# A change to a kernel

A Trainium2 kernel in raw Bass. Each change is traced through the code before it is run; then its result is given, and at the end why.

## The inputs

From the reference program:

~~~python
D_MODEL = 2048
BATCH = 1
SEQ = 512
DEPTH = 1
DEC_BATCH = 1
DEC_SEQ = 64
PAST_LEN = 128
CHUNK = 64
N_BRANCH = 3
BRANCH_W = 1024
POOL_WINDOWS = (2, 4, 8, 16)
N_POOL_GROUPS = 4
POOL_GROUP_W = BRANCH_W // N_POOL_GROUPS
POOL_STATE = 15
SB_HEADS = 8
SB_HEAD_DIM = BRANCH_W // SB_HEADS
SB_Q_BLOCK = 128
ML_HEADS = 4
ML_HEAD_DIM = BRANCH_W // ML_HEADS
F_BIAS_INIT = 3.0
RMS_EPS = 1e-6
NEG_BIG = -1e30
OFF_POOL = 0
OFF_SB_Q = OFF_POOL + BRANCH_W
OFF_SB_K = OFF_SB_Q + BRANCH_W
OFF_SB_V = OFF_SB_K + BRANCH_W
OFF_ML_Q = OFF_SB_V + BRANCH_W
OFF_ML_K = OFF_ML_Q + BRANCH_W
OFF_ML_V = OFF_ML_K + BRANCH_W
OFF_ML_O = OFF_ML_V + BRANCH_W
OFF_ML_I = OFF_ML_O + BRANCH_W
OFF_ML_F = OFF_ML_I + ML_HEADS
OFF_Z = OFF_ML_F + ML_HEADS
OFF_GATE = OFF_Z + N_BRANCH * BRANCH_W
IN_COLS = OFF_GATE + N_BRANCH * D_MODEL
kernel_name = "hybrid_pool_stickbreak_mlstm_stream_step"
_drawn_inputs = setup_inputs
def setup_inputs(seed: int = 0) -> dict:
    key = jax.random.key(seed)
    ks = jax.random.split(key, 20)
    nrm = jax.random.normal
    f32 = jnp.float32
    x_prompt = nrm(ks[0], (BATCH, SEQ, D_MODEL), f32)
    x_sample = nrm(ks[1], (DEC_BATCH, DEC_SEQ, D_MODEL), f32)
    cache_sb_k = nrm(ks[2], (DEPTH, DEC_BATCH, PAST_LEN, SB_HEADS, SB_HEAD_DIM), f32)
    cache_sb_v = nrm(ks[3], (DEPTH, DEC_BATCH, PAST_LEN, SB_HEADS, SB_HEAD_DIM), f32)
    state_pool = nrm(ks[4], (DEPTH, DEC_BATCH, POOL_STATE, BRANCH_W), f32)
    state_ml_c = 0.1 * nrm(ks[5], (DEPTH, DEC_BATCH, ML_HEADS, ML_HEAD_DIM, ML_HEAD_DIM), f32)
    state_ml_n = 0.1 * nrm(ks[6], (DEPTH, DEC_BATCH, ML_HEADS, ML_HEAD_DIM), f32)
    state_ml_m = 0.5 * nrm(ks[7], (DEPTH, DEC_BATCH, ML_HEADS), f32)
    g_pre = 1.0 + 0.05 * nrm(ks[8], (DEPTH, D_MODEL), f32)
    w_in = nrm(ks[9], (DEPTH, D_MODEL, IN_COLS), f32) * (D_MODEL ** -0.5)
    b_if = jnp.stack([0.1 * nrm(ks[10], (DEPTH, ML_HEADS), f32),
                      F_BIAS_INIT + 0.1 * nrm(ks[11], (DEPTH, ML_HEADS), f32)], axis=1)
    w_pool = nrm(ks[12], (DEPTH, N_POOL_GROUPS, POOL_GROUP_W, POOL_GROUP_W), f32) * (POOL_GROUP_W ** -0.5)
    pool_scale = 1.0 + 0.1 * nrm(ks[13], (DEPTH, BRANCH_W), f32)
    ml_hnorm = 1.0 + 0.05 * nrm(ks[14], (DEPTH, BRANCH_W), f32)
    w_branch = nrm(ks[15], (DEPTH, N_BRANCH, BRANCH_W, D_MODEL), f32) * (BRANCH_W ** -0.5)
    w_out = nrm(ks[16], (DEPTH, D_MODEL, D_MODEL), f32) * (D_MODEL ** -0.5)
    g_post = 1.0 + 0.05 * nrm(ks[17], (DEPTH, D_MODEL), f32)
    return {"x_prompt": x_prompt, "x_sample": x_sample,
            "cache_sb_k": cache_sb_k, "cache_sb_v": cache_sb_v, "state_pool": state_pool,
            "state_ml_c": state_ml_c, "state_ml_n": state_ml_n, "state_ml_m": state_ml_m,
            "g_pre": g_pre, "w_in": w_in, "b_if": b_if, "w_pool": w_pool, "pool_scale": pool_scale,
            "ml_hnorm": ml_hnorm, "w_branch": w_branch, "w_out": w_out, "g_post": g_post}
def setup_inputs(seed=0):
    import zlib
    import numpy as np
    out = dict(_drawn_inputs(seed))
    spreads = {}
    factors = {'cache_sb_k': 2.772, 'state_ml_n': 48.375, 'state_ml_m': 3.163, 'ml_hnorm': 3.575}
    for name, (base, spread) in spreads.items():
        noise = np.random.default_rng([zlib.crc32(name.encode()), seed]).standard_normal(out[name].shape)
        drawn = base * np.exp(spread * noise) if base else spread * noise
        out[name] = jnp.asarray(drawn.astype(out[name].dtype))
    for name, factor in factors.items():
        out[name] = (out[name] * factor).astype(out[name].dtype)
    return out
~~~

## The kernel

This version passes the check below. Parts that the changes do not touch are left out, as marked.

~~~python
import concourse.bass as bass
from concourse import mybir
from contextlib import ExitStack
F32 = mybir.dt.float32
F32R = mybir.dt.float32r
ALU = mybir.AluOpType
ACT = mybir.ActivationFunctionType
AXX = mybir.AxisListType.X
P = 128
D = 2048
KD = D // P
W = 1024
KW = W // P
TP, TS = 512, 64
T = TP + TS
TH = T // 2
PAST = 128
SBH, DH = 8, 128
MLH, MDH = 4, 256
MC = MDH // P
PG = 4
WINDOWS = (2, 4, 8, 16)
PST = 15
EPS = 1e-6
NBR = 3
OFF_POOL = 0
OFF_MI = 8 * W
OFF_Z = OFF_MI + 2 * MLH
OFF_G = OFF_Z + NBR * W
NT = TP // P
NB = NT + 1
UW = 2 * (PST + 1) + T
HK = 8
ROWS = 2 * MLH
IF_LO = 32
PAIRS = 68
IF_PAIR = 19
POOL_PAIRS = 16
MIX_W = (PST + 1 + T - TH, TH)
A11, A12, S1, S2, S4, S3, A22 = range(7)
RING_A = 3
ZT_SQ, ZT_SK, ZT_MQ, ZT_MK, ZT_MV, ZT_MO, ZT_ZSB, ZT_ZML, ZT_G = 0, 8, 16, 24, 32, 40, 48, 56, 64
ZT = 112
SQ, SK, SV, MQ, MK, MV, MO, ZSB, ZML, G0, G1, G2 = range(12)
GROUP_COLUMN = [W, 2 * W, 3 * W, 4 * W, 5 * W, 6 * W, 7 * W, OFF_Z + W, OFF_Z + 2 * W, OFF_G, OFF_G + D, OFF_G + 2 * D]
GROUP_TILE = [ZT_SQ, ZT_SK, None, ZT_MQ, ZT_MK, ZT_MV, ZT_MO, ZT_ZSB, ZT_ZML, ZT_G, ZT_G + KD, ZT_G + 2 * KD]
# ... lines 47 to 60 stand in the diff
SB_SEGS = [(0, 0), (1, 0), (0, 1), (1, 1)] + [(h, s) for h in range(2, H_SB - 2) for s in range(2)] + [(14, 0), (15, 0), (14, 1), (15, 1)]
SB_FIRST = 7
SB_SLOTS = [[1, 1, 1, 1]] * 3 + [[1, 1, 1, 0]] * 3
ML_SEGS = ([(16, 1), (17, 1)] + [(h, s) for h in range(H_SB + 2, H_ML - 2) for s in range(2)]
           + [(30, 0), (31, 0), (30, 1), (31, 1)])
ML_SLOTS = [[2, 1, 1, 2, 1, 1], [2, 1, 1, 2, 1, 1], [2, 1, 1, 1, 1, 1], [2, 1, 1, 2, 1, 0]]
SB_BLOCKS = [(0, 0, 512, 0), (1, 512, 384, 128), (3, 896, 128, 384), (2, 1024, 256, 256),
             ("past", 1280, 64, TP), (4, 1344, 64, TP)]
SB_W = 1408
SB_QUERIES = [(3, 0, 512), (2, 512, 384), (0, 896, 128), (1, 1024, 256)]
SB_PAST, SB_NEW = 1280, 1408
# ... lines 72 to 77 stand in the diff
SB_DIAGONAL = [(col + w - P, P) for _, col, w in SB_QUERIES] + [(SB_NEW, TS)]
SB_NEVER = -1.0e9
ML_MASKED = [(0, 0, 128), (512, 128, 128), (896, 256, 256), (1280, 512, 64)]
MASK_KEYS = [0, 1, 3, 2, 4]
MASK_W = 576
TOKEN0 = [0, 128, 256, 384, T - P]
Y_BLOCKS = [(0, P), (P, 64), (P + 64, P), (2 * P + 64, P), (3 * P + 64, P)]
Y_PART0, Y_PART0_W = (0, 1), P + 64
Y_WHOLE = (4, 2, 3)
Y_FULL = KD - 2
OUT_PAIRS = Y_FULL // 2
OUT_FIRST = 7 * PAIRS - 8
OUT_LAST = 7 * OUT_PAIRS - 1
SPILLED = (OUT_PAIRS - 1) * 2 * P
S4_READY, S3_READY, A22_READY, A21_READY = [2 * HK + j for j in range(1, 5)]
Y_STORES = [(0, 0, D), (1, 0, D // 2), (1, D // 2, D // 2), (4, 0, D), (2, 0, D // 2), (2, D // 2, D // 2),
            (3, 0, D // 2), (3, D // 2, D // 4), (3, 3 * D // 4, D // 4)]
N_OUT_SLICE = (153440 - 147456) // (4 * TH)
EM_MAX = 45.0
DEN_MIN = 1e-14
VECTORS = 4
GATE_LOADS = 10
class At:
    def __init__(self, base, i=0, per=0):
        self.base, self.i, self.per = base, i, per
    def __add__(self, n):
        return At(self.base + n, self.i, self.per)
    def times(self, m, plus=0):
        return At(self.base * m + plus, self.i, self.per * m)
    def half(self):
        assert self.per % 2 == 0
        return At(self.base // 2, self.i, self.per // 2)
    def value(self, plus=0):
        return self.i * self.per + (self.base + plus)
class Steps:
    def __init__(self, eng, sem):
        self.eng, self.sem, self.base, self.i, self.per, self.k = eng, sem, 0, 0, 0, 0
    def begin(self, i, per):
        self.i, self.per, self.k = i, per, 0
    def end(self, times):
        assert self.k == self.per, (self.k, self.per)
        self.base += self.per * times
    def link(self, ins):
        self.k += 1
        ins.then_inc(self.sem, 1)
        self.eng.wait_ge(self.sem, self.i * self.per + (self.base + self.k))
def x_segments(m):
    return [[(0, 0, 0, P)], [(0, P, 0, P)], [(0, 2 * P, 0, TH - 2 * P), (1, 0, TH - 2 * P, P)],
            [(1, 3 * P - TH, 0, P)], [(1, TP - TH, 0, TS)]][m]
X_BY_VECTOR = [(0, 0), (0, 1), (1, 0), (1, 1), (2, 0, 0), (2, 1, 0), (0, 2), (0, 3), (2, 0, 1), (2, 1, 1),
               (2, 2, 0), (2, 3, 0), (2, 2, 1), (2, 3, 1), (3, 0), (3, 1), (4, 0), (4, 1), (4, 2), (4, 3)]
X_BY_SCALAR = [(1, 2), (1, 3), (3, 2), (3, 3)]
def is_pool(p):
    return p < POOL_PAIRS and p % 4 < 2
def spill_of(p):
    return p - 8 if p >= POOL_PAIRS - 2 else 2 * (p // 4) + p % 4 - 2
def column_of(p):
    if is_pool(p):
        return (OFF_Z if p % 4 else OFF_POOL) + 2 * P * (p // 4)
    group, j = SPILLS[spill_of(p)]
    return GROUP_COLUMN[group] + 2 * P * j
def kind_of(p):
    if is_pool(p):
        return "Z" if p % 4 else "U"
    group, _ = SPILLS[spill_of(p)]
    return "turned" if group in TURNED else "silu" if group in (ZSB, ZML) else "plain" if group < MO else "sigmoid"
def before(p, kind):
    return len([q for q in range(p) if kind_of(q) == kind])
def tokens_stored(n):
    return 16 * TURN_DMAS * n
def product_at(p, j=0):
    if isinstance(p, int):
        p = At(p)
    if p.per == 0 and p.base < 3:
        return At(((), (None, None, None, 0, 1, 2, 3), (None, 4, None, 5, 6, 7, 8))[p.base][j])
    return p.times(7, (-12 if p.base < IF_PAIR else -9) + j)
def ring(n):
    return (n.base + 2) % RING_A
EARLY = [(0, 0), (0, 2), (1, 0), (1, 2), (2, 0), (2, 2), (0, 3), (0, 4), (0, 5), (0, 6), (1, 1)]
def parts_done(n):
# ... lines 158 to 161 left out
def sb_segs(i, step):
    at = SB_FIRST + sum(sum(x) for x in SB_SLOTS[:i - 2]) + sum(SB_SLOTS[i - 2][:step])
    return SB_SEGS[at:at + SB_SLOTS[i - 2][step]]
def sb_halves(i, *steps):
    return [h for step in steps for h, s in sb_segs(i, step) if s == 1]
# ... lines 167 to 188 left out
def only_turned(p):
    return not is_pool(p) and SPILLS[spill_of(p)][0] == SV
# ... lines 191 to 194 left out
def hybrid_layer(nc, x_prompt, x_sample, cache_sb_k, cache_sb_v, state_pool, state_ml_c, state_ml_n,
# ... lines 196 to 232 left out
    with ctx:
# ... lines 234 to 370 left out
        M = ctx.enter_context(nc.psum_tensor("M", [P, 4 * 512], F32))
# ... lines 372 to 460 left out
        g_ready, ghi_ready, glo_ready, g_stored = sem("g_ready"), sem("ghi_ready"), sem("glo_ready"), sem("g_stored")
# ... lines 462 to 492 left out
        def _(sp):
            def first(p, col):
# ... lines 495 to 499 left out
                sp.dma_start(raw_11(p), w_in_v[:, 0:HK, bass.ds(col, P)]).then_inc(wa_loaded[s], 16)
                sp.dma_start(raw_21(p), w_in_v[:, HK:KD, bass.ds(col, P)]).then_inc(wa_loaded[s + 1], 16)
            def second(p, col):
# ... lines 503 to 509 left out
                sp.dma_start(raw_12(p), w_in_v[:, 0:HK, bass.ds(col + P, P)]).then_inc(wa_loaded[2], 16)
                sp.dma_start(raw_22(p), w_in_v[:, HK:KD, bass.ds(col + P, P)]).then_inc(wa_loaded[3], 16)
# ... lines 512 to 519 left out
            def gate_weights():
                sp.wait_ge(g_stored, 32 * PG)
# ... lines 522 to 580 left out
            def head_gate(i):
                if i >= 2:
                    sp.wait_ge(glo_ready, PG + i - 1)
# ... lines 584 to 594 left out
            sp.wait_ge(wpool_done, PG + 1)
# ... lines 596 to 602 left out
            sp.wait_ge(g_stored, 32 * PG)
# ... lines 604 to 670 left out
            def ml_z(i):
                sp.wait_ge(glo_ready, PG + SBH + MC * i)
# ... lines 673 to 683 left out
            sp.wait_ge(g_stored, 32 * (PG + 4))
# ... lines 685 to 688 left out
            sp.wait_ge(g_stored, 32 * (PG + SB_STORED))
# ... lines 690 to 698 left out
            for i in range(MLH):
# ... lines 700 to 716 left out
                else:
                    sp.wait_ge(gt_free, 2)
                    sp.wait_ge(g_stored, 32 * (PG + SB_STORED + 4))
                    gated(2, 0)
                merge_gate(h + 6)
                if not more:
                    sp.wait_ge(wb_used, H_ML)
                    sp.wait_ge(g_stored, 32 * (PG + SB_STORED + ML_STORED))
# ... lines 725 to 730 left out
            def out_first(q):
                if q == 0:
                    sp.wait_ge(glo_ready, PG + SBH + MC * MLH)
# ... lines 734 to 790 left out
        def _(pe):
# ... lines 792 to 892 left out
            def gate_products():
                n = product_at(IF_PAIR) + (-3)
                pe.wait_ge(g_ready, PG)
                pe.wait_ge(urow_copied, PG + 1)
# ... lines 897 to 920 left out
                    if 1 in hooks:
                        hooks[1]()
                    pe.wait_ge(c22_done, p.value())
                    product(n + 1, prev, A22, False).then_inc(wa_used, 1)
                    pe.wait_ge(c11_done, p.value())
                    product(n + 2, bank_d, A12, True, made.get(A12)).then_inc(wa_used, 1)
                if 3 in hooks:
                    hooks[3]()
                if p.base > 1:
                    pe.wait_ge(c12_done, p.value())
                    product(product_at(p, 3), bank_c, S1, True).then_inc(wa_used, 1)
                pe.wait_ge(s1_ready, p.value(1))
                product(product_at(p, 4), a, S2, False, made.get(S2)).then_inc(wa_used, 1)
                pe.wait_ge(s5_ready, p.value(1))
                product(product_at(p, 5), bank_c, S4, False, made.get(S4)).then_inc(wa_used, 1)
                pe.wait_ge(s2_ready, p.value(1))
                product(product_at(p, 6), a, S3, False, made.get(S3)).then_inc(wa_used, 1)
            def spool_columns():
                pe.wait_ge(spool_loaded, 16)
                pe.wait_ge(c12_done, 1)
                transposes([(M[:, 16 * j:16 * j + PST], spool[0:PST, j * P:(j + 1) * P]) for j in range(KW)]
                           ).then_inc(sptr_done, 1)
            def last_rows(g):
                def go():
                    pe.wait_ge(c21_done, 4 * g + 1)
                    pe.wait_ge(urow_copied, g + 1)
                    pe.wait_ge(g_ready, g)
                    transposes([(M[0:PST, 1536 + P * (2 * c + s):1536 + P * (2 * c + s + 1)], zs0[:, c, o:o + PST])
                                for c in range(2) for s, o in enumerate((1 + TP, UW - PST))]).then_inc(urtr_done, 1)
                return go
            def mix(g):
                def go():
                    pe.wait_ge(pooled_ready, g + 1)
                    if g == 0:
                        pe.wait_ge(c11_done, 3)
                        pe.wait_ge(c21_done, 3)
                    pe.wait_ge(wp_loaded, 16 * (g + 1))
                    pe.wait_ge(g_ready, g)
                    pe.wait_ge(urow_copied, g + 2)
                    for c in range(2):
                        for part, a in enumerate((PST + 1, PST + 1 + MIX_W[0])):
                            for k in range(2):
                                i = nc.tensor.matmul(mixed(c, part), wp[:, k, c * P:(c + 1) * P], pa[:, k, a:a + MIX_W[part]],
                                                     start=k == 0, stop=k == 1)
                    i.then_inc(wpool_done, 1)
                return go
            for p in range(1, PAIRS):
                hooks = {}
                if p == 1:
                    hooks[3] = spool_columns
                if p < POOL_PAIRS and p % 4 == 2:
                    hooks[1] = last_rows(p // 4)
                if p < POOL_PAIRS and p % 4 == 3:
                    hooks[3] = mix(p // 4)
                if p == IF_PAIR:
                    gate_products()
                if p == IF_PAIR + 2:
                    pe.wait_ge(if_read, 2)
                pair_products(At(p), hooks)
            def seg(h, s):
                if s == 0:
                    pe.wait_ge(wb_lo_ready, h + 1)
                    if h == 0:
                        pe.wait_ge(c12_done, PAIRS)
                    elif h == 1:
                        pe.wait_ge(c21_done, PAIRS)
                    else:
                        pe.wait_ge(psum_read, h - 1)
                if h % KD == 0:
                    pe.wait_ge(gt_loaded[s], 32 * (h // KD + 1))
                direct = {H_SB: PG + SBH, H_ML: PG + SBH + MC * MLH}
                slot, out = h % RING_B, pair(At(h))
                for k in range(4 * s, 4 * s + 4):
                    if h in direct and k >= KW - 2:
                        pe.wait_ge(glo_ready, direct[h] - (KW - 1 - k))
                    for q, (ws, xs_) in enumerate(((wb_hi, gt_hi), (wb_hi, gt_lo), (wb_lo, gt_hi))):
                        for b in range(2):
                            i = nc.tensor.matmul(out[:, b, :], ws[:, slot, k, :], xs_[:, k, b * TH:(b + 1) * TH],
                                                 start=k == 0 and q == 0, stop=k == HK - 1 and q == 2)
                if s == 1:
# ... lines 1001 to 1016 stand in the diff
                nc.tensor.matmul(M[0:TS, SB_NEW:SB_NEW + TS], qT[:, TP:T], kT[:, TP:T], start=True, stop=True
                                 ).then_inc(z_done, 1)
            def weights_to_keys(i):
                pe.wait_ge(a_ready, i + 1)
                if i + 1 < SBH:
                    pe.wait_ge(zs_ready, i + 2)
                if i:
                    pe.wait_ge(g_ready, PG + i)
                A = XA[i % 2]
                at = {qb: col for qb, col, w in SB_QUERIES}
                transposes([(M[:, col + (qb * P - q0):col + (qb * P - q0) + P], A[:, at[qb] + kb * P:at[qb] + (kb + 1) * P])
                            for kb, col, w, q0 in SB_BLOCKS[:4] for qb in range(kb, NT)]
                           + [(M[:, SB_PAST:SB_PAST + TS], A[0:TS, SB_PAST:SB_PAST + P]),
                              (M[0:TS, SB_PAST + TS:SB_W], A[0:TS, SB_NEW:SB_NEW + TS])]).then_inc(at_done, 1)
            def weigh_values(i):
                pe.wait_ge(at_read, i + 1)
                pe.wait_ge(v_loaded[i % 2], 32 * (i // 2 + 1))
                pe.wait_ge(past_v_loaded, 16 * (i + 1))
                for s, (kb, col, w, q0) in enumerate(SB_BLOCKS[:4]):
                    nc.tensor.matmul(M[:, 1536 + q0:1536 + q0 + w], v_tok[i % 2][:, kb + 1, :],
                                     XD[:, col:col + w], start=s == 0, stop=s == 3)
                out = M[:, SB_OUT:SB_OUT + TS]
                nc.tensor.matmul(out, past_v[:, :], XD[:, SB_PAST:SB_PAST + TS], start=True, stop=False)
                nc.tensor.matmul(out, v_tok[i % 2][0:TS, 0, :], XD[0:TS, SB_PAST + TS:SB_W], start=False, stop=True
                                 ).then_inc(av_done, 1)
            seg(0, 0)
            pe.wait_ge(c22_done, PAIRS)
            product(At(product_at(PAIRS).base), bank_a[1], A22, False).then_inc(wa_used, 1)
            scores(0)
            seg(1, 0)
            seg(0, 1)
            scores(1)
            seg(1, 1)
            seg(2, 0)
            seg(2, 1)
            weights_to_keys(0)
# ... lines 1053 to 1060 stand in the diff
                    seg(h, s)
                weigh_values(i - 1)
                for h, s in sb_segs(i, 3):
                    seg(h, s)
            seg(H_SB - 2, 0)
            seg(H_SB - 1, 0)
            weights_to_keys(SBH - 1)
            seg(H_SB - 2, 1)
            weigh_values(SBH - 1)
            seg(H_SB - 1, 1)
            seg(H_SB, 0)
            seg(H_SB + 1, 0)
            def weigh(out, kb, v, col, w, opens, closes):
                if v == 2:
                    terms = [(ones_r[:, :], S_hi), (ones_r[:, :], S_lo)]
                else:
                    cols = slice(v * P, (v + 1) * P)
                    terms = [(mv_hi[:, kb, cols], S_hi), (mv_lo[:, kb, cols], S_hi), (mv_hi[:, kb, cols], S_lo)]
                for s, (lhs, S) in enumerate(terms):
                    nc.tensor.matmul(out, lhs, S[:, col:col + w], start=opens and s == 0,
                                     stop=closes and s == len(terms) - 1)
            def ml_head(i):
                pe.wait_ge(mk_loaded, 16 * (i + 1))
                if i:
                    pe.wait_ge(state_ready, i + 1)
                else:
                    pe.wait_ge(at_read, SBH)
                for blocks in (range(NT), [NT]):
                    if not i and blocks[0]:
                        pe.wait_ge(g_ready, PG + SBH)
                    m = transposes([(M[:, MDH * j + P * c:MDH * j + P * (c + 1)], ml_k[:, c, TOKEN0[j]:TOKEN0[j] + P])
                                    for j in blocks for c in range(MC)])
                m.then_inc(mktr_done, 1)
                for h, s in ml_segs(i, 0):
                    seg(h, s)
                pe.wait_ge(kw_ready, i + 1)
                pe.wait_ge(mq_loaded, 16 * (i + 1))
                for kb, col, w, q0 in ML_BLOCKS:
                    for c in range(MC):
                        m = nc.tensor.matmul(M[:, col:col + w], ml_k[:, c, TOKEN0[kb]:TOKEN0[kb] + P],
                                             ml_q[:, c, q0:q0 + w], start=c == 0, stop=c == MC - 1)
                m.then_inc(scores_done, 1)
                for h, s in ml_segs(i, 1):
                    seg(h, s)
                pe.wait_ge(sw_ready, i + 1)
                pe.wait_ge(mv_loaded, 16 * (i + 1))
                transposes([(M[:, MDH * j + P * c:MDH * j + P * (c + 1)], ml_v[:, c, TOKEN0[j]:TOKEN0[j] + P])
                            for j in range(NB) for c in range(MC)]).then_inc(mvtr_done, 1)
                for h, s in ml_segs(i, 2):
                    seg(h, s)
                pe.wait_ge(slo_ready, i + 1)
                pe.wait_ge(mvtok_ready, i + 1)
                pe.wait_ge(c0_loaded, 16 * (i + 1))
                for v in range(3):
                    for s, (kb, col, w, q0) in enumerate(ML_BLOCKS[:4]):
                        weigh(M[:, 512 * v + q0:512 * v + q0 + w], kb, v, col, w, s == 0, s == 3)
                for v in range(3):
                    out = M[:, 1536 + TS * v:1536 + TS * (v + 1)]
                    weigh(out, 4, v, 1280, TS, True, False)
                    for c in range(MC):
                        lhs = n0b[:, c, :] if v == 2 else c0[:, c, v * P:(v + 1) * P]
                        m = nc.tensor.matmul(out, lhs, qw[:, c, :], start=False, stop=c == MC - 1)
                m.then_inc(num_done, 1)
                for h, s in ml_segs(i, 3):
                    seg(h, s)
                for b in range(2):
                    pe.wait_ge(squares_ready, 2 * i + b + 1)
                    m = nc.tensor.matmul(M[:, 512 * b:512 * b + TH], ones[:, :], W_ml[:, b * TH:(b + 1) * TH],
                                         start=True, stop=True)
                m.then_inc(ssq_done, 1)
                for h, s in ml_segs(i, 4):
                    seg(h, s)
                pe.wait_ge(ssq_read, i + 1)
                for c in range(MC):
                    for stream, blocks in enumerate((range(NT), [NT])):
                        out = M[:, 1024 * stream + 512 * c:1024 * stream + 512 * c + MDH + 2]
                        for kb in blocks:
                            for s, (mk, mv) in enumerate(((mk_hi, mv_hi), (mk_hi, mv_lo), (mk_lo, mv_hi))):
                                m = nc.tensor.matmul(out, mk[:, kb, c * P:(c + 1) * P], mv[:, kb, :],
                                                     start=kb == blocks[0] and s == 0, stop=kb == blocks[-1] and s == 2)
                m.then_inc(state_done, 1)
                for h, s in ml_segs(i, 5):
                    seg(h, s)
            for i in range(MLH):
                ml_head(i)
            seg(H_ML, 0)
            seg(H_ML + 1, 0)
            seg(H_ML, 1)
            seg(H_ML + 1, 1)
            for h in range(H_ML + 2, H_OUT):
                seg(h, 0)
                seg(h, 1)
# ... lines 1153 to 1259 left out
        def _(act):
# ... lines 1261 to 1424 left out
            def pool_hi(g):
                act.wait_ge(g_ready, g + 1)
# ... lines 1427 to 1484 left out
            def gated_hi(k, stored, src):
                act.wait_ge(g_ready, k + 1)
                act.wait_ge(g_stored, 32 * stored)
                nc.scalar.activation(g_hi[:, :], src, ACT.Copy).then_inc(ghi_ready, 1)
            def gated_hi_direct(k, h, tile, src):
                act.wait_ge(g_ready, k + 1)
# ... lines 1491 to 1498 left out
            for i in range(2, SBH):
                split_hi(At(2 * i + 1))
                weights_a(i - 1)
                gated_hi(PG + i - 2, PG + i - 2, zsb[i % 2][:, :])
# ... lines 1503 to 1506 left out
            gated_hi_direct(PG + SBH - 2, H_SB, SBH - 2, zsb[0][:, :])
            gated_hi_direct(PG + SBH - 1, H_SB, SBH - 1, zsb[1][:, :])
            def ml_head(i):
# ... lines 1510 to 1528 left out
                if i:
                    k = MC * i - 1
                    gated_hi(PG + SBH + k, PG + SB_STORED + k, zml[:, 1, :])
# ... lines 1532 to 1543 left out
                if i < MLH - 1:
                    gated_hi(PG + SBH + MC * i, PG + SB_STORED + MC * i, zml[:, 0, :])
                else:
                    for c in range(MC):
                        gated_hi_direct(PG + SBH + MC * i + c, H_ML, ML_STORED + c, zml[:, c, :])
# ... lines 1549 to 1703 left out
        def _(dve):
# ... lines 1705 to 1914 left out
            def gate_outputs():
                dve.wait_ge(wa_used, product_at(IF_PAIR).value())
                dve.wait_ge(vectors_loaded, 16 * VECTORS)
                dve.wait_ge(urow_stored, 32 * PG)
# ... lines 1919 to 1971 left out
            def pool_gate(g):
                def go():
# ... lines 1974 to 1981 left out
                    i.then_inc(g_ready, 1)
# ... lines 1983 to 2049 left out
            for p in range(3, PAIRS):
# ... lines 2051 to 2068 left out
                if p == PAST_PAIR + 1:
# ... lines 2070 to 2121 left out
            def gate_head(i):
# ... lines 2123 to 2126 left out
                nc.vector.tensor_tensor(z[:, 0:TP], M[:, 1536:2048], z[:, 0:TP], ALU.mult).then_inc(g_ready, 1)
# ... lines 2128 to 2154 left out
            for i in range(2, SBH):
# ... lines 2156 to 2161 left out
                gated_lo(PG + i - 2, zsb[i % 2][:, :])
# ... lines 2163 to 2179 left out
            gated_lo_direct(PG + SBH - 2, SBH - 2, zsb[0][:, :])
            gated_lo_direct(PG + SBH - 1, SBH - 1, zsb[1][:, :])
# ... lines 2182 to 2185 left out
            def decay_rows(i):
# ... lines 2187 to 2190 left out
                for kb, col, w, q0 in ML_BLOCKS:
                    last = nc.vector.tensor_scalar(W_ml[:, col:col + w], G_h[:, q0:q0 + w], acol[:, kb, i:i + 1], 0.0,
# ... lines 2193 to 2209 left out
            def gate(i):
                dve.wait_ge(zg_ready, i + 1)
                for c in range(MC):
                    steps.link(nc.vector.tensor_tensor(num[:, c, :], num[:, c, :], den[:, :], ALU.mult))
                    nc.vector.scalar_tensor_tensor(zml[:, c, :], num[:, c, :], hnorm[:, i * MC + c:i * MC + c + 1],
                                                   zml[:, c, :], ALU.mult, ALU.mult).then_inc(g_ready, 1)
            def ml_head(i):
# ... lines 2217 to 2228 left out
                if i:
                    decay_rows(i)
                    gated_lo(PG + SBH + MC * (i - 1), zml[:, 0, :])
# ... lines 2232 to 2250 left out
                if i:
                    gated_lo(PG + SBH + MC * (i - 1) + 1, zml[:, 1, :])
# ... lines 2253 to 2255 left out
                if i:
                    dve.wait_ge(g_ready, PG + SBH + MC * i)
# ... lines 2258 to 2281 left out
                if i == MLH - 1:
                    for c in range(MC):
                        gated_lo_direct(PG + SBH + MC * i + c, ML_STORED + c, zml[:, c, :])
# ... lines 2285 to 2295 left out
            def form_sums(k):
                dve.wait_ge(merged_done, KD + 2 * k + 2)
                if k == 0:
                    dve.wait_ge(state_stored, 32 * MLH)
                    dve.wait_ge(g_stored, 32 * (PG + SB_STORED + ML_STORED))
# ... lines 2301 to 2499 left out
        def _(pool):
# ... lines 2501 to 2534 left out
            def apply_mask(X, masked):
                for col, c, w in masked:
                    i = nc.gpsimd.tensor_tensor(X[:, col:col + w], X[:, col:col + w], mask[:, c:c + w], ALU.mult)
# ... lines 2538 to 2555 left out
            def store_tokens(p):
                group, j = SPILLS[spill_of(p.base)]
# ... lines 2558 to 2563 left out
            def store_pair(p, kind):
                group, j = SPILLS[spill_of(p.base)]
# ... lines 2566 to 2592 left out
            def load_gate_rows():
# ... lines 2594 to 2596 left out
                pool.wait_ge(g_stored, 32 * PG)
                pool.wait_ge(urow_stored, 32 * PG)
                pool.wait_ge(wpool_done, PG + 1)
# ... lines 2600 to 2626 left out
            for p in range(PAIRS):
# ... lines 2628 to 2632 left out
                if p < POOL_PAIRS and p % 4 == 3 and g < PG - 1:
# ... lines 2634 to 2640 left out
                if p == PAST_PAIR:
                    load_past_rows()
                if p == PAST_PAIR + 1:
# ... lines 2644 to 2651 left out
            for i in range(SB_STORED):
                store_gated(PG + i, KW + i)
            pool.wait_ge(tok_stored, tokens_stored(before(PAIRS, "turned")))
            build_mask()
            def ml_head(i):
                pool.wait_ge(W_ready, i + 1)
                apply_mask(W_ml, ML_MASKED).then_inc(Wm_ready, 1)
                if i:
                    for c in range(MC):
                        store_gated(PG + SBH + MC * (i - 1) + c, 2 * KW + MC * (i - 1) + c)
# ... lines 2662 to 2728 left out
~~~

## The check

Each version is built for the chip and then run in the instruction-level simulator with its race detector on. The run must end, and the outputs must be finite and agree with the reference within bounds. A version can fail by a data race, a semaphore race, a deadlock, NaN or inf, wrong values, a read of memory that it has not written, or a refusal by the build. The simulator fills memory that was never written with NaN and refuses most reads of bytes that still belong to an earlier tile.

## Change 1, to the kernel above

~~~diff
--- before.py
+++ after.py
@@ -47,14 +47,14 @@
 TURNED = (SK, SV)
 def members(group, a=0, b=4):
     return [(group, j) for j in range(a, b)]
-SPILLS = members(SQ) + members(MQ) + members(G0, 0, 8) + members(G1, 0, 3)
+SPILLS = members(SQ) + members(MQ) + members(MK) + members(MV) + members(G0, 0, 8) + members(G1, 0, 1)
 for to_turn, plain in zip(members(SK) + members(SV), members(ZSB) + members(ZML)):
     SPILLS += [to_turn, plain]
-SPILLS += members(MK) + members(MV) + members(G1, 3, 8) + members(MO) + members(G2, 0, 8)
+SPILLS += members(G1, 1, 8) + members(MO) + members(G2, 0, 8)
 TURN = 32
 TURN_PARTS = P // TURN
 TURN_DMAS = 4 * TURN_PARTS
-PAST_PAIR = 25
+PAST_PAIR = 31
 RAW_B, RING_B = 2, 4
 H_POOL, H_SB, H_ML, H_OUT = 0, 16, 32, 48
 SB_STORED, ML_STORED = SBH - 2, 2 * MLH - 2
@@ -72,6 +72,7 @@
 SB_ROWS = [(col, col + w) for _, col, w in SB_QUERIES] + [(SB_PAST, SB_NEW + TS)]
 SB_QW = SB_NEW + TS
 SB_OUT = SB_QW
+SB_BANK = 1024
 ML_BLOCKS = [(0, 0, 512, 0), (1, 512, 384, 128), (3, 896, 128, 384), (2, 1024, 256, 256),
              (4, 1280, 64, TP)]
 ML_W = 1344
@@ -1001,16 +1002,20 @@
                     i.then_inc(wb_used, 1)
                 elif h in (H_SB - 1, H_ML - 1):
                     i.then_inc(gt_free, 1)
-            def scores(i):
+            def scores(i, between=()):
                 pe.wait_ge(kq_loaded[i % 2], 32 * (i // 2 + 1))
                 pe.wait_ge(past_k_loaded[i % 2], 16 * (i // 2 + 1))
                 if i:
                     pe.wait_ge(zs_ready, i)
                 if i >= 2:
                     pe.wait_ge(at_read, i - 1)
-                    pe.wait_ge(g_ready, PG + i - 1)
                 qT, kT = queries_of(i), keys_of(i)
                 for qb, col, w in SB_QUERIES:
+                    if col >= SB_BANK:
+                        for h, s in between:
+                            seg(h, s)
+                        if i >= 2:
+                            pe.wait_ge(g_ready, PG + i - 1)
                     nc.tensor.matmul(M[:, col:col + w], qT[:, qb * P:(qb + 1) * P], kT[:, 0:w], start=True, stop=True)
                 nc.tensor.matmul(M[0:TS, SB_PAST:SB_PAST + P], qT[:, TP:T], past_kT[i % 2][:, :],
                                  start=True, stop=True)
@@ -1053,8 +1058,8 @@
             seg(3, 0)
             weigh_values(0)
             for i in range(2, SBH):
-                scores(i)
-                for h, s in sb_segs(i, 0) + sb_segs(i, 1):
+                scores(i, sb_segs(i, 0))
+                for h, s in sb_segs(i, 1):
                     seg(h, s)
                 weights_to_keys(i - 1)
                 for h, s in sb_segs(i, 2):
~~~

### Trace

1. The diff, hunk by hunk.
   - `SPILLS`: order changes. All of MK, all of MV, G0 and one G1 member now precede the interleaved turned pairs; seven G1 members, MO and G2 follow. It touches `column_of`, `kind_of`, `spill_of` users, `before` and the store order.
   - `PAST_PAIR`: 25 becomes 31. It moves `load_past_rows()` and the work at `PAST_PAIR + 1`.
   - `SB_BANK = 1024`: new constant, a column of `M`.
   - `scores(i, between=())`: the `g_ready` wait moves from before all matmuls to before the query block at column 1024 or above, and the `between` segs are issued first.
   - Loop `for i in range(2, SBH)`: `sb_segs(i, 0)` moves inside `scores`; `sb_segs(i, 1)` stays behind it.

2. Count of `SPILLS`. Before: 4+4+8+3 = 19, then 16 interleaved, then 4+4+5+4+8 = 25, total 60. After: 4+4+4+4+8+1 = 25, then 16, then 7+4+8 = 19, total 60. Pool pairs are p = 0,1,4,5,8,9,12,13, eight of them, and 68 - 8 = 60. G1 is cut as `0, 1` and `1, 8`, so j = 0..7 appears once. Every group member is present once, so no DRAM tile is missing or duplicated.

3. `spill_of` by hand. p = 2 gives 0, p = 11 gives 2*2+3-2 = 5, p = 14 gives 6, p = 67 gives 59. New pairs: SQ 2,3,6,7; MQ 10,11,14,15; MK 16-19; MV 20-23; G0 24-31; G1 32; SK 33,35,37,39; SV 41,43,45,47; ZSB and ZML on even pairs 34-48; G1 49-55; MO 56-59; G2 60-67. Before, the first turned pair was 27 and the last 41. Columns come from `GROUP_COLUMN[group] + 2 * P * j`, so weights and destination group move together.

4. Does the past-row work still precede the turned pairs by the same distance? Before: 27 - 25 = 2. After: 33 - 31 = 2. The shift is 6 for both, which keeps parity and the residue modulo `RING_A` = 3. Buffers that alternate by 2 or 3 see the same phase. The `PAST_PAIR` uses in the printed Pool and Vector loops take the name, not a number.

5. Kinds around `IF_PAIR` = 19. Pairs 16-23 were "sigmoid" and are "plain" now. `gate_products` and `gate_outputs` key on `IF_PAIR` and on `product_at(IF_PAIR)`, which depend on p only and not on the kind. The PE side of `pair_products` has no kind test. The staging code for plain and sigmoid is left out, so its buffer counts cannot be checked; the printed helper `before(p, kind)` recomputes counts from the new order. This residue stays open, with nothing printed against it.

6. Totals that later phases await. `tok_stored` is awaited at `tokens_stored(before(PAIRS, "turned"))`: eight turned pairs in both orders, so the value is unchanged. G1 and G2 remain before pair 68. MK and MV are stored earlier than before, which can only help their loads. SK and SV are stored later, with the last at pair 47 of 67. The waits of `kq_loaded` loads are in left-out lines, but a count by kind or total moves with the list.

7. `scores` banks. `M` is four banks: 0-511, 512-1023, 1024-1535, 1536-2047. `SB_QUERIES` yields columns 0 (512 wide), 512 (384), 896 (128), 1024 (256). The first three stay in banks 0 and 1, ending exactly at 1024. Only the fourth meets `col >= SB_BANK`, so `between` and the wait run once, not twice. `SB_PAST` at 1280 and `SB_NEW` at 1408 follow the wait too.

8. What did the `g_ready` wait protect? `gate_head` multiplies `M[:, 1536:2048]`, bank 3; the 64 sample columns sit at `SB_OUT` = 1408+64 = 1472, bank 2. Neither is in bank 0 or 1. The Trainium skill's PSUM page says engines must be kept apart by bank and quadrant, so a Vector read of banks 2 and 3 beside PE writes of banks 0 and 1 is legal. For i = 2 the wait is `PG + 1` = 5, so head 0's output has been gated before bank 2 is written.

9. Are banks 0 and 1 free at the earlier moment? Their last contents before `scores(2)` are the transposes of `weights_to_keys(0)`, copied to `XD` before `at_read` reaches 1. `pe.wait_ge(at_read, i - 1)` stays ahead of the first matmul, and `weigh_values(0)` already waited for `at_read` 1. Scores of head 1 were read by `zs_ready` 2, which also stays (`zs_ready, i`). For i = 7: `at_read` 6 and `zs_ready` 7, both before column 0. The banks are free on each trip.

10. Accumulation in bank 2. Each score matmul is `start=True, stop=True`, so no group is open across the inserted segs; `seg` writes `pair(At(h))`, not `M`. The `weigh_values` group at `SB_OUT` closed earlier in PE order.

11. Can the moved segs deadlock? They now precede `z_done`. `SB_FIRST` = 7 indexes (3,1). Step 0 gives i=2 (3,1), i=3 (5,1), i=4 (7,1), i=5 (9,1), i=6 (11,0), i=7 (12,1). Second halves have no `psum_read` or `wb_lo_ready` wait, and h is not 0 modulo 16, so `gt_loaded` is not awaited. They close at once.

12. Segment (11,0) at i=6 waits `wb_lo_ready` 12 and `psum_read` 10. The question: does either come only after `z_done` of head 6? Head 9 finished in trip 5, step 0, and `sb_halves(5, 0, ...)` names its merge by that trip. Scalar runs `split_hi(At(2 * i + 1))`, which is head 11 in trip 5, one trip before use. The low split and merge positions in Vector lines 2156-2161 are left out. The indexing puts both in trip 5, whose awaited scores are head 5's, already issued. No cycle shows in printed lines.

13. Does the moved `g_ready` wait form a cycle? `gate_head(i - 2)` needs `av_done` of head i - 2, issued in the previous trip. Releasing segs earlier than that wait removes a dependency for them. `weights_to_keys(i - 1)` still finds `g_ready` at `PG + i - 1`. Calls `scores(0)` and `scores(1)` use the empty default and no wait, as before.

14. Weighing. The riskiest new access is the PE write of `M` columns 0-1023 while `gate_head` may read banks 2 and 3; it closes by `if col >= SB_BANK` with the wait inside, plus the kept `at_read` wait. The next risk is a hidden order on Vector that puts head 9's merge or head 11's low split behind `z_done` of head 6, which would hang. The last is a hidden count tied to the old spill order. Neither has printed evidence. The forecast is a pass.

Verdict before the run: it passes the check (chance of passing: 80 in 100).

### Result

The version passed the check. It also gave the right result on a Trainium2 chip.

## Why change 1 passed

A near version failed with a data race:

~~~text
PsumBankConflict: PSUM bank conflict (core 0): DVE READ(M) and the earlier PE WRITE(M) both use PSUM bank 6, partitions 0-31, and nothing orders them: the earlier instruction is PE instruction #11682 and engine DVE is only synchronized with PE instructions through #11678.
Prior Instruction I-13837 :  PE Matmult out=[dt.float32@M_set+1024:[[2048, 128], [1, 256]]] in=[dt.float32@qk0_128_set+576:[[1152, 128], [1, 256]], dt.float32@qk0_128_set+128:[[1152, 128], [1, 128]]] start_tensor_calc=True stop_tensor_calc=True tile_size=(128, 128) tile_position=(0, 0) 
[cut]
~~~

From that version to this one:

~~~diff
--- before.py
+++ after.py
@@ -73,4 +73,5 @@
 SB_QW = SB_NEW + TS
 SB_OUT = SB_QW
+SB_BANK = 1024
 ML_BLOCKS = [(0, 0, 512, 0), (1, 512, 384, 128), (3, 896, 128, 384), (2, 1024, 256, 256),
              (4, 1280, 64, TP)]
@@ -1002,5 +1003,5 @@
                 elif h in (H_SB - 1, H_ML - 1):
                     i.then_inc(gt_free, 1)
-            def scores(i):
+            def scores(i, between=()):
                 pe.wait_ge(kq_loaded[i % 2], 32 * (i // 2 + 1))
                 pe.wait_ge(past_k_loaded[i % 2], 16 * (i // 2 + 1))
@@ -1011,4 +1012,9 @@
                 qT, kT = queries_of(i), keys_of(i)
                 for qb, col, w in SB_QUERIES:
+                    if col >= SB_BANK:
+                        for h, s in between:
+                            seg(h, s)
+                        if i >= 2:
+                            pe.wait_ge(g_ready, PG + i - 1)
                     nc.tensor.matmul(M[:, col:col + w], qT[:, qb * P:(qb + 1) * P], kT[:, 0:w], start=True, stop=True)
                 nc.tensor.matmul(M[0:TS, SB_PAST:SB_PAST + P], qT[:, TP:T], past_kT[i % 2][:, :],
@@ -1053,6 +1059,6 @@
             weigh_values(0)
             for i in range(2, SBH):
-                scores(i)
-                for h, s in sb_segs(i, 0) + sb_segs(i, 1):
+                scores(i, sb_segs(i, 0))
+                for h, s in sb_segs(i, 1):
                     seg(h, s)
                 weights_to_keys(i - 1)
~~~

The weak spot is `M`'s third bank, columns 1024-1535. It holds head i-2's sample output at `SB_OUT` = 1472, and `scores(i)` rewrites it from column 1024 on. `pe.wait_ge(at_read, i - 1)` covers only the copies of the earlier transposes, not this output, which is written afterwards by `weigh_values`. What keeps the bank safe is `pe.wait_ge(g_ready, PG + i - 1)`, inside `if col >= SB_BANK`. It comes before the first write of the third bank. The blocks at columns 0, 512 and 896 end at 1024, so they use only the first two banks and may go earlier.

The near version's `scores` went from the `at_read` wait straight to `qT, kT`, with no `g_ready` wait. Its message names the PE write at `M_set+1024`, 256 wide, which is query block 1. A DVE read of `M` in PSUM bank 6 is unordered with it. The read is likely the sample-token part of `gate_head`, whose line is not printed.

The rule is in the message and on the PSUM page: accesses by two engines to one bank and quadrant must be ordered, even on different columns. The `seg` calls placed before the wait write `pair(At(h))`, not `M`. The chip run of this version was right; the near version on a chip is not run.

The trace in hindsight. The forecast was right. Steps 7 and 8 decided it: only the column-1024 block and what follows touch the third bank, and the moved `g_ready` wait stands before them. Recounts agree: 60 spill entries in both orders, turned pairs 33 to 47, first `between` segments (3,1), (5,1), (7,1), (9,1), (11,0), (12,1), and `PG + 1` = 5 at i = 2.

Step 5 left the staging code open, step 12 placed head 9's merge and head 11's low split by inference from left-out Vector lines, and step 13 assumed where `gate_head` is called. The pass settles these for this version: no deadlock, race or bad value arose from the new spill order or from the moved segments.

To carry over. When a PE wait is moved later past matmuls into a multi-bank PSUM tensor, list the bank of each matmul. Check that the wait still precedes the first write into any bank another engine may be reading, even at other columns.
